# A change to a kernel

A Trainium2 kernel in Tile. Each change is traced through the code before it is run; then its result is given, and at the end why.

## The inputs

From the reference program:

~~~python
D_MODEL = 1024
BATCH = 1
SEQ = 512
DEPTH = 1
PLE_DIM = 256
DA_HEADS = 8
DA_HEAD_DIM = 64
DA_V_DIM = 2 * DA_HEAD_DIM
DA_QK_WIDTH = DA_HEADS * 2 * DA_HEAD_DIM
DA_V_WIDTH = DA_HEADS * DA_V_DIM
GDN_QK_HEADS = 8
GDN_V_HEADS = 16
GDN_K_DIM = 128
GDN_V_DIM = 128
GDN_QK_WIDTH = GDN_QK_HEADS * GDN_K_DIM
GDN_V_WIDTH = GDN_V_HEADS * GDN_V_DIM
GDN_CONV_CH = 2 * GDN_QK_WIDTH + GDN_V_WIDTH
CONV_WIDTH = 4
CHUNK = 64
Q_BLOCK = 128
D_FF = 4 * D_MODEL
EPS = 1e-6
IN_SIZES = (DA_QK_WIDTH, DA_QK_WIDTH, DA_V_WIDTH, GDN_CONV_CH, GDN_V_WIDTH, GDN_V_HEADS, GDN_V_HEADS, D_MODEL, D_MODEL)
IN_WIDTH = sum(IN_SIZES)
kernel_name = 'hybrid_diffattn_gdn_block'
~~~

The reference program's inputs, by name, type and shape:

~~~text
x: float32 [1, 512, 1024]
p: float32 [1, 1, 512, 256]
pre_mix_norm: float32 [1, 1024]
w_in: float32 [1, 1024, 11296]
conv_w: float32 [1, 4, 4096]
lambda_q1: float32 [1, 64]
lambda_k1: float32 [1, 64]
lambda_q2: float32 [1, 64]
lambda_k2: float32 [1, 64]
da_sub_norm: float32 [1, 128]
gdn_a_log: float32 [1, 16]
gdn_dt_bias: float32 [1, 16]
gdn_out_norm: float32 [1, 128]
w_branch_a: float32 [1, 1024, 1024]
w_branch_b: float32 [1, 2048, 1024]
w_out: float32 [1, 1024, 1024]
post_mix_norm: float32 [1, 1024]
pre_mlp_norm: float32 [1, 1024]
w_up: float32 [1, 1024, 4096]
w_down: float32 [1, 4096, 1024]
post_mlp_norm: float32 [1, 1024]
w_ple: float32 [1, 256, 1024]
w_ple_gate: float32 [1, 1024, 1024]
ple_norm: float32 [1, 1024]
~~~

## The kernel

This version passes the check below. Parts that the changes do not touch are left out, as marked.

~~~python
import math
from contextlib import ExitStack
import concourse.bass as bass
import concourse.tile as tile
from concourse import mybir
from concourse._compat import with_exitstack
F32 = mybir.dt.float32
F32R = mybir.dt.float32r
I32 = mybir.dt.int32
AF = mybir.ActivationFunctionType
ALU = mybir.AluOpType
AX = mybir.AxisListType
PSUM = bass.MemoryType.PSUM
DRAM = bass.MemoryType.DRAM
T = 512
D = 1024
KD = D // 128
NC = T // 128
FF = 4096
EPS = 1e-6
NEG = -1.0e30
C_ID, C_TRI, C_MJI, C_MQK, C_IDT = (128 * i for i in range(5))
C_NM = C_IDT + 128
C_W = C_NM + 1
G_MIX, G_PMIX, G_MLP, G_PMLP, G_PLE = (8 * i for i in range(5))
G_SUB, G_OUT, G_CONV = 40, 41, 42
G_W = 42 + 128
@with_exitstack
def hybrid_block(ctx, tc, xT, pT, w1, wba, wa, wb, wo, wup, wdn, wple, wpg, vecs, rows, consts, out):
    nc = tc.nc
    V, S, PE, G = nc.vector, nc.scalar, nc.tensor, nc.gpsimd
    mult, add, sub, mx = ALU.mult, ALU.add, ALU.subtract, ALU.max
    def pool_(name, **k):
        return tc.tile_pool(name=name, reuse_waits="tile", **k)
    const = ctx.enter_context(pool_("const", bufs=1))
    wpool = ctx.enter_context(pool_("wpool", bufs=2))
    sc = ctx.enter_context(pool_("sc", bufs=1))
    dram = ctx.enter_context(tc.tile_pool(name="dram", bufs=1, space=DRAM))
    pd = ctx.enter_context(tc.tile_pool(name="pd", bufs=3, space=PSUM))
    pa = ctx.enter_context(tc.tile_pool(name="pa", bufs=1, space=PSUM))
    pb = ctx.enter_context(tc.tile_pool(name="pb", bufs=2, space=PSUM))
    pt = ctx.enter_context(tc.tile_pool(name="pt", bufs=2, space=PSUM))
    upool_ = pool_("upool", bufs=1, side="right")
    upool = upool_.__enter__()
    C = const.tile([128, C_W], F32, name="C")
    vec = const.tile([128, G_W], F32, name="vec")
    row = const.tile([128, 288], F32, name="row")
    ones = const.tile([128, 128], F32, name="ones")
# ... lines 49 to 55 left out
    def bc(ap, shape, axis):
        return ap.unsqueeze(axis).broadcast_to(shape)
    spent = [0.0]
    def mm(ps, lhsT, rhs, start=True, stop=True, **k):
        n = 1
        for i in rhs.shape[1:]:
            n *= i
        spent[0] += max(n / 2200.0, 0.025) if rhs.dtype == F32R else n / (1170.0 if k else 585.0)
        PE.matmul(ps, lhsT=lhsT, rhs=rhs, start=start, stop=stop, **k)
    def transpose(ps, src):
        mm(ps, src, ident, is_transpose=True)
    def rsqrt(pool, r, x, n):
        h = pool.tile([128, n], F32, name="nw_h")
        t = pool.tile([128, n], F32, name="nw_t")
        V.tensor_scalar(r.bitcast(I32), x.bitcast(I32), -0.5, 1597463007.0, op0=mult, op1=add)
        V.tensor_scalar(h, x, -0.5, None, op0=mult)
        for _ in range(3):
            V.tensor_tensor(t, r, r, op=mult)
            V.tensor_tensor(t, t, h, op=mult)
            V.scalar_tensor_tensor(r, in0=t, scalar=1.5, in1=r, op0=add, op1=mult)
    def split(hi, lo, src, eng=None):
        S.copy(hi, src)
        (eng or V).tensor_tensor(lo, src, hi.bitcast(F32), op=sub)
    def act(t):
        return [t[:, k] for k in range(t.shape[1])]
    def load_raw(src, kt):
        raw = wpool.tile([128, kt, 128], F32, name=f"raw{kt}", tag="raw", bufs=3)
        nc.sync.dma_start(raw, src)
        return raw
    def load_w(src, kt, lo=None, raw=None):
        if raw is None:
            raw = load_raw(src, kt)
        whi = wpool.tile([128, kt, 128], F32R, name=f"whi{kt}", tag="whi")
        wlo = wpool.tile([128, kt, 128], F32R, name=f"wlo{kt}", tag="wlo")
        if lo == "dma":
            S.copy(whi, raw)
            S.activation(wlo, whi.bitcast(F32), AF.Copy, scale=-1.0)
            nc.gpsimd.dma_start(wlo, raw, accum_op=add)
        else:
            split(whi, wlo, raw, lo)
        return whi, wlo
    def dense(ps, w, a, kt, sl=slice(0, T), k0=0, first=True, last=True):
        (wh, wl), (ah, al) = w, a
        for _ in dense_steps(ps, w, a, kt, sl, k0, first, last):
            pass
    def dense_steps(ps, w, a, kt, sl=slice(0, T), k0=0, first=True, last=True):
        (wh, wl), (ah, al) = w, a
        for k in range(kt):
            mm(ps, wh[:, k], ah[k0 + k][:, sl], start=first and k == 0, stop=False)
            mm(ps, wh[:, k], al[k0 + k][:, sl], start=False, stop=False)
            yield
        for k in range(kt):
            mm(ps, wl[:, k], ah[k0 + k][:, sl], start=False, stop=last and k == kt - 1)
            if k % 2:
                yield
    def norm_bc(pool, pp, sss, eps):
        n = sss[0].shape[1] // 128
        pss = pp.tile([128, n], F32, name="pss", tag="t")
# ... lines 114 to 116 left out
        ms = pool.tile([128, n], F32, name="nb_ms")
        r = pool.tile([128, n], F32, name="nb_r")
        V.tensor_scalar(ms, pss, 1.0 / D, eps, op0=mult, op1=add)
        rsqrt(pool, r, ms, n)
        dg = pool.tile([128, n, 128], F32, name="nb_dg")
        V.tensor_tensor(dg, bc(ident, [128, n, 128], 1), bc(r, [128, n, 128], 2), op=mult)
        psr = pp.tile([128, 128 * n], F32, name="psr", tag="t")
        PE.matmul(psr, lhsT=ones, rhs=dg.rearrange("p c j -> p (c j)"), start=True, stop=True)
        return psr
    def newdense(src, a, kt=KD, lo=None, raw=None):
        w = load_w(src, kt, lo, raw)
        ps = pd.tile([128, T], F32, name="ps")
        dense(ps, w, a, kt)
        return ps
    oa_d = dram.tile([8, 128, T], F32, name="oa_d")
    ob_d = dram.tile([16, 128, T], F32, name="ob_d")
    pp_d = dram.tile([KD, 128, T], F32, name="pp_d")
    g_d = dram.tile([16, 128, T], F32, name="g_d")
    u = (act(upool.tile([128, KD, T], F32R, name="u_hi")), act(upool.tile([128, KD, T], F32R, name="u_lo")))
    with pool_("pro", bufs=2) as pool:
        pr = pool.tile([128, 2, T], F32, name="pr", bufs=1)
        nc.sync.dma_start(pr, pT)
        raws = [load_raw(wple[d], 2) for d in range(2)]
        x = pool.tile([128, KD, T], F32, name="x", bufs=1)
# ... lines 141 to 144 left out
        ss = pool.tile([128, T], F32, name="ss", bufs=1)
        for k in range(KD):
            q = ss if k == 0 else pool.tile([128, T], F32, name="sq")
# ... lines 148 to 151 left out
        for k in range(KD):
            t = pool.tile([128, T], F32, name="ut")
            V.scalar_tensor_tensor(t, in0=psr, scalar=vec[:, G_MIX + k:G_MIX + k + 1], in1=x[:, k], op0=mult, op1=mult)
            split(u[0][k], u[1][k], t, V)
        ph = pool.tile([128, 2, T], F32R, name="p_hi", bufs=1)
        pl = pool.tile([128, 2, T], F32R, name="p_lo", bufs=1)
        split(ph, pl, pr)
        p2 = act(ph), act(pl)
        for d in range(KD):
            ps = newdense(wple[d], p2, 2, G, raw=raws[d] if d < 2 else None)
            pp = pool.tile([128, T], F32, name="pp")
# ... lines 163 to 165 left out
    NH = 16
    beta, eg, nbeg, edec, gc_t, egl = (sc.tile([128, NC, NH], F32, name=n) for n in ("beta", "eg", "nbeg", "edec", "gc_t", "egl"))
    nlam = sc.tile([128, 1], F32, name="nlam")
    cw = sc.tile([128, 32, 4], F32, name="cw")
    V.tensor_scalar(cw.rearrange("p a b -> p (a b)"), vec[:, G_CONV:G_CONV + 128], 0.5, None, op0=mult)
    gout = sc.tile([128, 1], F32, name="gout")
    V.tensor_scalar(gout, vec[:, G_OUT:G_OUT + 1], 0.5, None, op0=mult)
    lam0 = 0.8 - 0.6 * math.exp(0.0)
    gsub = sc.tile([128, 1], F32, name="gsub")
    V.tensor_scalar(gsub, vec[:, G_SUB:G_SUB + 1], 1.0 - lam0, None, op0=mult)
    gcr_d = dram.tile([NH, T], F32, name="gcr_d")
    ber_d = dram.tile([NH, T], F32, name="ber_d")
    def scalars():
        with pool_("sct", bufs=1) as pool:
            raw = wpool.tile([128, KD, 32], F32, name="ba_raw", tag="raw", bufs=3)
            nc.sync.dma_start(raw, wba)
            wz = [wpool.tile([128, KD, 128], F32R, name="ba_" + n, tag=n) for n in ("whi", "wlo")]
# ... lines 183 to 185 left out
            ps = pd.tile([128, T], F32, name="ps")
            dense(ps, wz, u, KD)
            ba = pool.tile([128, T], F32, name="ba")
            S.copy(ba[:32], ps[:32])
            th = pool.tile([16, T], F32, name="th16")
# ... lines 191 to 193 left out
            pst = pb.tile([128, NC, 32], F32, name="pst", tag="b")
# ... lines 195 to 199 left out
            y, e, z, z2, p, g = (pool.tile(shp, F32, name=n) for n in ("sy", "se", "sz", "sz2", "sp", "sg"))
# ... lines 201 to 213 left out
            ea = pool.tile([128, 16], F32, name="ea")
# ... lines 215 to 217 left out
            psc = pb.tile([128, 2, NC, NH], F32, name="psc", tag="b")
# ... lines 219 to 226 left out
            psg = pb.tile([128, T], F32, name="psg", tag="b")
            for c in range(NC):
                PE.matmul(psg[:16, c * 128:(c + 1) * 128], lhsT=g[:, c], rhs=tri, start=True, stop=True)
            gcr = pool.tile([16, T], F32, name="gcr")
            S.copy(gcr, psg[:16])
            nc.sync.dma_start(gcr_d, gcr)
            ltmp = pool.tile([128, 64], F32, name="ltmp")
            ls = pool.tile([128, 2], F32, name="ls")
# ... lines 235 to 240 left out
    ld_d = dram.tile([8, 64, 256], F32, name="ld_d")
    ud_d = dram.tile([8, 32, 32, 32], F32, name="ud_d")
    bp_ = pool_("bp", bufs=1, side="right")
    bp = bp_.__enter__()
    TT = bp.tile([128, 8, 2, 32], F32, name="TT")
    TA = bp.tile([128, 8, 2, 32], F32, name="TA")
    Yx = bp.tile([128, 8, 2, 32], F32, name="Yx")
    Y6 = bp.tile([128, 8, 64], F32, name="Y6")
    T3 = bp.tile([128, 8, 32], F32, name="T3")
    Ye = bp.tile([128, 8, 2, 16], F32, name="Ye")
    Ubuf = [bp.tile([128, 8, 128], F32, name=f"U{i}") for i in range(2)]
# ... lines 252 to 261 left out
    ppool = ppool_.__enter__()
    done = set()
    chains = []
    URGENT = {"S": 120, "T": 120, "U": 120, "B": 120, "A": 60, "I": 0}
    clock = [0.0]
    def step(c):
# ... lines 268 to 270 left out
        with tc.high_priority(offset=URGENT[c[4][0]]):
            r = next(c[2], None)
        clock[0] += spent[0] - s0
        if r is None:
            chains.remove(c)
            done.add(c[4])
        else:
            r = r if isinstance(r, tuple) else (r,)
            c[0], c[1] = clock[0] + r[0], r[1:]
    def fill(units):
        units = list(units)
        ws = {}
        for i, (key, src, lo, then, *after) in enumerate(units):
            if any(m not in done for m in after):
                yield tuple(after)
            for j in range(i, min(i + 2, len(units))):
                if j not in ws:
                    ws[j] = load_w(units[j][1], KD, units[j][2])
            ps = pd.tile([128, T], F32, name="ps")
            for _ in dense_steps(ps, ws.pop(i), u, KD):
                yield ()
            then(ps)
            done.add(key)
    held = [()]
    def run(filler, until):
        while any(m not in done for m in until):
            open_ = [c for c in chains if all(m in done for m in c[1])]
            ready = [c for c in open_ if c[0] <= clock[0]]
            if ready:
                step(ready[0])
            elif held[0] is not None and all(m in done for m in held[0]):
                s0 = spent[0]
                held[0] = next(filler, None)
                clock[0] += spent[0] - s0
            else:
                clock[0] = min(c[0] for c in open_)
    def conv_silu(ps, dst, j):
        acc = ppool.tile([128, T], F32, name="acc", bufs=2)
        S.activation(acc, ps, AF.Identity, scale=cw[:, j, 3:4])
        for w in (2, 1, 0):
            s = 3 - w
            V.scalar_tensor_tensor(acc[:, s:], in0=ps[:, :T - s], scalar=cw[:, j, w:w + 1], in1=acc[:, s:], op0=mult, op1=add)
        S.activation(dst, acc, AF.Tanh)
        V.scalar_tensor_tensor(dst, in0=dst, scalar=1.0, in1=acc, op0=add, op1=mult)
    def lower(h):
        return "dma" if h else V
    st_ = {h: {} for h in range(8)}
    def key_tile(hk):
        def then(ps):
            st_[hk]["kq"] = kq = ppool.tile([128, 2, T], F32, name="kq")
            conv_silu(ps, kq[:, 0], 8 + hk)
        return ("K", hk), w1[24 + 8 + hk], lower(hk), then, ("kq_read", hk - 1)
    def query_tile(hk):
        return ("P", hk), w1[24 + hk], lower(hk), lambda ps: conv_silu(ps, st_[hk]["kq"][:, 1], hk)
    def value_tile(hk, i):
        def then(ps):
            vraw = st_[hk]["vraw", i] = ppool.tile([128, T], F32, name=f"vraw{i}")
            conv_silu(ps, vraw, 16 + 2 * hk + i)
        return ("V", hk, i), w1[24 + 16 + 2 * hk + i], lower(hk), then, ("v_read", hk - 1, i)
    def gate_tile(hk, i):
        def then(ps):
            th = bp.tile([128, T], F32, name="zth")
            S.activation(th, ps, AF.Tanh, scale=0.5)
            zs = st_[hk]["zs", i] = bp.tile([128, T], F32, name=f"zs{i}", bufs=2)
            V.scalar_tensor_tensor(zs, in0=th, scalar=1.0, in1=ps, op0=add, op1=mult)
        return ("Z", hk, i), w1[56 + 2 * hk + i], "dma", then, ("B", hk - 2)
    def gdn_a(hk):
        d = st_[hk]
        kq = d["kq"]
        ss = gpool.tile([128, 2, NC], F32, name="gss")
        def squares(ps, n):
            for c in range(NC):
                junk = gpool.tile([128, 128], F32, name="junk")
                S.activation(junk, ps[:, c], AF.Square, accum_out=ss[:, n, c:c + 1])
        psk = pa.tile([128, NC, 128], F32, name="psk", tag="a")
        for c in range(NC):
            transpose(psk[:, c], kq[:, 0, c * 128:(c + 1) * 128])
        squares(psk, 0)
        kt = d["kt"] = bp.tile([128, NC, 128], F32, name="kt", bufs=2)
        S.copy(kt, psk)
        kqh, kql = d["kqs"] = [bp.tile([128, 2, T], F32R, name=f"kq{n}", bufs=2) for n in "hl"]
        for n in range(2):
            split(kqh[:, n], kql[:, n], kq[:, n], V if n == 0 else G)
        dts = gpool.tile([128, 2, NC, 128], F32, name="dt")
        bds = gpool.tile([128, 2, NC, 128], F32, name="bB")
        for i in range(2):
            hv = 2 * hk + i
            nc.sync.dma_start(dts[:, i], gcr_d[hv:hv + 1, :].rearrange("o (c i) -> o c i", c=NC).broadcast_to([128, NC, 128]))
            nc.sync.dma_start(bds[:, i], ber_d[hv:hv + 1, :].rearrange("o (c i) -> o c i", c=NC).broadcast_to([128, NC, 128]))
            for c in range(NC):
                V.scalar_tensor_tensor(dts[:, i, c], in0=dts[:, i, c], scalar=gc_t[:, c, hv:hv + 1], in1=mji, op0=sub, op1=add)
            S.activation(dts[:, i], dts[:, i], AF.Exp)
            G.tensor_tensor(bds[:, i], bds[:, i], dts[:, i], op=mult)
        yield 4.0
        psq = pa.tile([128, NC, 128], F32, name="psq", tag="a")
        for c in range(NC):
            transpose(psq[:, c], kq[:, 1, c * 128:(c + 1) * 128])
        done.add(("kq_read", hk))
        squares(psq, 1)
        r2 = d["r2"] = bp.tile([128, NC], F32, name="r2k", bufs=2)
        eq = d["eq"] = bp.tile([128, NC], F32, name="eq", bufs=2)
        edr = d["edr"] = bp.tile([128, 2, NC], F32, name="edr", bufs=2)
        V.tensor_scalar(ss[:, 0], ss[:, 0], EPS, None, op0=add)
        V.reciprocal(r2, ss[:, 0])
        hs = slice(2 * hk, 2 * hk + 2)
        V.tensor_tensor(edr, edec[:, :, hs].rearrange("p c i -> p i c"), bc(r2, [128, 2, NC], 1), op=mult)
        yield 5.0, ("B_read", hk - 2)
        B = d["B"] = bp.tile([128, 2, NC, 128], F32, name="B", bufs=2)
        intra = d["intra"] = bp.tile([128, 2, NC, 128], F32, name="intra", bufs=2)
        for cc in range(2):
            psx = pa.tile([128, 2, 2, 128], F32, name="psx", tag="a")
            for c in range(2):
                c0 = (2 * cc + c) * 128
                ch = slice(c0, c0 + 128)
                mm(psx[:, c], kqh[:, 0, ch], kqh[:, :, ch], stop=False)
                mm(psx[:, c], kql[:, 0, ch], kqh[:, :, ch], start=False, stop=False)
                mm(psx[:, c], kqh[:, 0, ch], kql[:, :, ch], start=False)
            for c in range(2):
                ch = 2 * cc + c
                V.scalar_tensor_tensor(B[:, :, ch], in0=bc(psx[:, c, 0], [128, 2, 128], 1), scalar=r2[:, ch:ch + 1], in1=bds[:, :, ch], op0=mult, op1=mult)
            cs = slice(2 * cc, 2 * cc + 2)
            V.tensor_tensor(intra[:, :, cs], bc(psx[:, :, 1], [128, 2, 2, 128], 1), dts[:, :, cs], op=mult)
            if cc == 0:
                yield 3.0
        Bf = B.rearrange("p i c n -> p (i c) n")
        for b in range(8):
            bs = slice(16 * b, 16 * b + 16)
            dst = ld_d[hk].rearrange("(s e b) (r n) -> s b r e n", s=2, b=4, r=16)[b % 2, b // 2]
            nc.sync.dma_start(dst, Bf[bs, :, bs])
        rk = gpool.tile([128, NC], F32, name="rk")
        bir = gpool.tile([128, 2, NC], F32, name="bir")
        rsqrt(gpool, rk, ss[:, 0], NC)
        V.tensor_tensor(rk, rk, ss[:, 0], op=mult)
        V.tensor_tensor(bir, beta[:, :, hs].rearrange("p c i -> p i c"), bc(rk, [128, 2, NC], 1), op=mult)
        V.tensor_scalar(eq, ss[:, 1], EPS, 128.0 * EPS, op0=add, op1=mult)
        vb = d["vb"] = bp.tile([128, 2, NC, 128], F32, name="vb", bufs=2)
        for i in range(2):
            yield 3.0
            psv = pa.tile([128, NC, 128], F32, name="psv", tag="a")
            for c in range(NC):
                transpose(psv[:, c], d["vraw", i][:, c * 128:(c + 1) * 128])
            done.add(("v_read", hk, i))
            V.tensor_tensor(vb[:, i], psv, bc(bir[:, i], [128, NC, 128], 2), op=mult)
    def gdn_i(hk):
        d = st_[hk]
        L = gpool.tile([128, 16, 16], F32, name="L")
        for q in range(2):
            nc.sync.dma_start(L[64 * q:64 * q + 64].rearrange("p r n -> p (r n)"), ld_d[hk])
        Uq = gpool.tile([128, 8, 16], F32, name="Uq")
        tmp = gpool.tile([128, 128], F32, name="tmpq")
        V.tensor_copy(Uq.rearrange("p m r -> p (m r)"), idT)
        yield 8.0
        for j in range(15):
            m, r = j // 2 + 1, 15 - j
            tv = tmp[:, :r * m].rearrange("p (m r) -> p m r", m=m)
            V.tensor_tensor(tv, bc(L[:, j, j + 1:], [128, m, r], 1), bc(Uq[:, :m, j], [128, m, r], 2), op=mult)
            V.tensor_tensor(Uq[:, :m, j + 1:], Uq[:, :m, j + 1:], tv, op=sub)
            if j % 2:
                yield 1.4
        for q in range(2):
            for i in range(2):
                h16, p = slice(16 * i, 16 * i + 16), 64 * q + 32 * i
                nc.sync.dma_start(ud_d[hk][:, h16, h16].rearrange("p (m q) n -> p q m n", q=2)[:, q], Uq[p:p + 32])
        U = d["U"] = Ubuf[hk % 2]
        for b in range(4):
            nc.sync.dma_start(U[32 * b:32 * b + 32, :, 32 * b:32 * b + 32], ud_d[hk].rearrange("(e b) j n -> b j e n", b=4)[b])
    def gdn_u(hk):
        B, U = (st_[hk][n] for n in "BU")
        Bf = B.rearrange("p i c n -> p (i c) n")
        U4 = U.rearrange("p e (k n) -> p e k n", k=4)
        bq = b0, b1, b2, b3 = [slice(32 * i, 32 * i + 32) for i in range(4)]
        yield 18.0
        T16 = [TT[:, :, 0], TA[:, :, 1], TT[:, :, 1], T3]
        for i in range(4):
            V.transpose(T16[i][bq[i]], U4[bq[i], :, i])
        Y16 = [Ye[:, :, 0], Yx[:, :, 0, :16], Ye[:, :, 1], Yx[:, :, 1, :16]]
        yield 6.0
        psY16 = pb.tile([128, 8, 16], F32, name="psY16", tag="b")
        for e in range(8):
            for i in range(4):
                mm(psY16[bq[i], e], Bf[:, e, bq[i]], T16[i][:, e, :16])
        for i in range(4):
            if i % 2:
                S.activation(Y16[i][bq[i]], psY16[bq[i]], AF.Copy, scale=nm16[bq[i]])
            else:
                V.tensor_scalar(Y16[i][bq[i]], psY16[bq[i]], nm16[bq[i]], None, op0=mult)
        yield 2.0
        psU16 = pb.tile([128, 8, 16], F32, name="psU16", tag="b")
        for e in range(8):
            for i in range(4):
                mm(psU16[32 * i:32 * i + 16, e], Y16[i][:, e], U4[:, e, i, 16:])
        for i in range(4):
            (S.copy if i % 2 else V.tensor_copy)(U4[32 * i:32 * i + 16, :, i, 16:], psU16[32 * i:32 * i + 16])
        yield 2.0
        V.transpose(TT[b0, :, 0], U4[b0, :, 0])
        V.transpose(TT[b2, :, 1], U4[b2, :, 2])
        V.transpose(TA[b1, :, 1], U4[b1, :, 1])
        V.tensor_copy(TA[b0, :, 0], TT[b0, :, 0])
        yield 5.0
        psY = pb.tile([128, 8, 32], F32, name="psY", tag="b")
        for e in range(8):
            mm(psY[b1, e], Bf[:, e, b1], TT[:, e, 0])
            mm(psY[b3, e], Bf[:, e, b3], TT[:, e, 1])
        V.tensor_scalar(Yx[b1, :, 0], psY[b1], -1.0, None, op0=mult)
        S.activation(Yx[b3, :, 1], psY[b3], AF.Copy, scale=-1.0)
        yield 2.0
        psT = pb.tile([128, 8, 32], F32, name="psT", tag="b")
        for e in range(8):
            mm(psT[b1, e], U[:, e, b1], Yx[:, e, 0])
        V.tensor_copy(TA[b1, :, 0], psT[b1])
        psU = pb.tile([128, 8, 32], F32, name="psU", tag="b")
        for e in range(8):
            mm(psU[b0, e], Yx[:, e, 0], U4[:, e, 1])
            mm(psU[b2, e], Yx[:, e, 1], U4[:, e, 3])
        S.copy(U4[b0, :, 1], psU[b0])
        V.tensor_copy(U4[b2, :, 3], psU[b2])
        yield 2.0
        ps6 = pb.tile([128, 8, 64], F32, name="ps6", tag="b")
        for e in range(8):
            mm(ps6[64:, e], Bf[:, e, 64:], TA[:, e])
        done.add(("B_read", hk))
        S.activation(Y6[64:], ps6[64:], AF.Copy, scale=-1.0)
        yield 2.0
        ps7 = pb.tile([64, 8, 64], F32, name="ps7", tag="b")
        for e in range(8):
            mm(ps7[:, e], Y6[:, e], U[:, e, 64:128])
        V.tensor_copy(U[:64, :, 64:128], ps7)
        yield 2.0
    def gdn_s(hk):
        d = st_[hk]
        (kqh, kql), kt, vb, intra, U, r2, edr = (d[n] for n in ("kqs", "kt", "vb", "intra", "U", "r2", "edr"))
        o = d["o"] = [bp.tile([128, NC, 128], F32, name=f"o{i}") for i in range(2)]
        sso = d["sso"] = bp.tile([128, 2, NC], F32, name="sso")
        St = None
        for c in range(NC):
            c0 = c * 128
            if c:
                psS = pb.tile([128, 2, 2, 128], F32, name="psS", tag="b")
                ch = slice(c0, c0 + 128)
                for n in range(2):
                    mm(psS[:, n], kqh[:, n, ch], Sh, stop=False)
                    mm(psS[:, n], kql[:, n, ch], Sh, start=False, stop=False)
                    mm(psS[:, n], kqh[:, n, ch], Sl, start=False)
                X = bp.tile([128, 2, 128], F32, name="X")
                qs = bp.tile([128, 2, 128], F32, name="qs")
                for i in range(2):
                    hv = 2 * hk + i
                    V.scalar_tensor_tensor(X[:, i], in0=psS[:, 0, i], scalar=nbeg[:, c, hv:hv + 1], in1=vb[:, i, c], op0=mult, op1=add)
                for i in range(2):
                    hv = 2 * hk + i
                    S.activation(qs[:, i], psS[:, 1, i], AF.Identity, scale=eg[:, c, hv:hv + 1])
                xs = X
                yield 2.5
            else:
                xs = vb[:, :, 0]
            psV = pb.tile([128, 2, 128], F32, name="psV", tag="b")
            for i in range(2):
                mm(psV[:, i], U[:, 4 * i + c], xs[:, i])
            if c < NC - 1:
                vs = bp.tile([128, 2, 128], F32, name="vs")
                for i in range(2):
                    V.tensor_scalar(vs[:, i], psV[:, i], edr[:, i, c:c + 1], None, op0=mult)
            vn = bp.tile([128, 2, 128], F32, name="vn")
            S.activation(vn, psV, AF.Identity, scale=r2[:, c:c + 1])
            yield 2.5
            if c < NC - 1:
                psN = pb.tile([128, 2, 128], F32, name="psN", tag="b")
                mm(psN, kt[:, c], vs)
                Sn = bp.tile([128, 2, 128], F32, name="Sn", bufs=2)
                if c:
                    for i in range(2):
                        hv = 2 * hk + i
                        V.scalar_tensor_tensor(Sn[:, i], in0=St[:, i], scalar=egl[:, c, hv:hv + 1], in1=psN[:, i], op0=mult, op1=add)
                else:
                    V.tensor_copy(Sn, psN)
                St = Sn
                Sh, Sl = (bp.tile([128, 2, 128], F32R, name=f"S{n}") for n in "hl")
                split(Sh, Sl, St)
            psO = pb.tile([128, 2, 128], F32, name="psO", tag="b")
            for i in range(2):
                mm(psO[:, i], intra[:, i, c], vn[:, i])
            for i in range(2):
                if c:
                    V.tensor_tensor(o[i][:, c], psO[:, i], qs[:, i], op=add)
                else:
                    V.tensor_copy(o[i][:, c], psO[:, i])
                junk = bp.tile([128, 128], F32, name="bjunk")
                S.activation(junk, o[i][:, c], AF.Square, accum_out=sso[:, i, c:c + 1])
            if c < NC - 1:
                yield 3.0
    def gdn_n(hk):
        d = st_.pop(hk)
        o, sso, eq = (d[n] for n in ("o", "sso", "eq"))
        rt = bp.tile([128, 2, NC], F32, name="rt")
        V.scalar_tensor_tensor(sso, in0=sso, scalar=1.0 / 128.0, in1=bc(eq, [128, 2, NC], 1), op0=mult, op1=add)
        rsqrt(bp, rt.rearrange("p a c -> p (a c)"), sso.rearrange("p a c -> p (a c)"), 2 * NC)
        for i in range(2):
            V.tensor_tensor(o[i], o[i], bc(rt[:, i], [128, NC, 128], 2), op=mult)
        yield 11.0
        for i in range(2):
            zs = d["zs", i]
            psoT = pb.tile([128, T], F32, name="psoT", tag="b")
            for c in range(NC):
                transpose(psoT[:, c * 128:(c + 1) * 128], o[i][:, c])
            V.scalar_tensor_tensor(zs, in0=psoT, scalar=gout, in1=zs, op0=mult, op1=mult)
            nc.sync.dma_start(ob_d[2 * hk + i], zs)
    at_ = {h: {} for h in range(8)}
    top, bot = slice(0, 64), slice(64, 128)
    def aq_tile(h):
        def then(ps):
            q = at_[h]["q"] = [apool.tile([128, T], F32R, name=f"q{s}", bufs=2) for s in range(2)]
            for s, hi, lo in ((0, top, bot), (1, bot, top)):
                S.activation(q[s][hi], ps[hi], AF.Copy, scale=0.125)
                V.scalar_tensor_tensor(q[s][lo], in0=ps[hi], scalar=0.125, in1=q[s][hi].bitcast(F32), op0=mult, op1=sub)
        return ("aq", h), w1[h], lower(h), then, ("T", h - 2)
    def ak_tile(h):
        def then(ps):
            kh = at_[h]["kh"] = [apool.tile([128, T], F32R, name=f"k{s}") for s in range(2)]
            kl = at_[h]["kl"] = [apool.tile([128, T], F32R, name=f"kl{s}") for s in range(2)]
            for s, hi, lo in ((0, top, bot), (1, bot, top)):
                S.copy(kh[s][hi], ps[hi])
                S.copy(kh[s][lo], ps[hi])
                V.tensor_tensor(kl[s][hi], ps[hi], kh[s][hi].bitcast(F32), op=sub)
                S.copy(kl[s][lo], kl[s][hi].bitcast(F32))
        return ("ak", h), w1[8 + h], lower(h), then, ("k_read", h - 1)
    def av_tile(h):
        def then(ps):
            vT = at_[h]["vT"] = apool.tile([128, T], F32, name="vT")
            S.copy(vT, ps)
        return ("av", h), w1[16 + h], lower(h), then, ("av_read", h - 1)
    def attn(h):
        d = at_.pop(h)
        q, kh, kl, vT = (d[n] for n in ("q", "kh", "kl", "vT"))
        yield 1.5
        psv = pt.tile([128, NC, 128], F32, name="psav", tag="t")
        for c in range(NC):
            transpose(psv[:, c], vT[:, c * 128:(c + 1) * 128])
        done.add(("av_read", h))
        vt = apool.tile([128, NC, 128], F32, name="vt", tag="vt")
        S.copy(vt, psv)
        oo = apool.tile([128, NC, 128], F32, name="oo")
        sso = apool.tile([128, NC], F32, name="asso")
        l2 = apool.tile([128, NC], F32, name="l2")
        yield 1.5
        for b in range(NC):
            n = (b + 1) * 128
            st = apool.tile([128, 4], F32, name="st", bufs=3)
            ws = []
            for s in range(2):
                pss = pt.tile([128, T], F32, name="psat", tag="t")
                m, bs = max(n, 256), slice(b * 128, n)
                mm(pss[:, :m], q[s][:, bs], kh[s][:, :m], stop=False)
                mm(pss[:, :m], q[s][:, bs], kl[s][:, :m], start=False)
                V.tensor_tensor(pss[:, b * 128:n], pss[:, b * 128:n], mqk, op=add)
                V.tensor_reduce(st[:, s:s + 1], pss[:, :n], axis=AX.X, op=mx, negate=True)
                w = apool.tile([128, T], F32, name="aw", bufs=3)
                S.activation(w[:, :n], pss[:, :n], AF.Exp, bias=st[:, s:s + 1], accum_out=st[:, 2 + s:3 + s])
                ws.append(w)
            if b == NC - 1:
                done.add(("k_read", h))
            rr = apool.tile([128, 1], F32, name="rr", bufs=3)
            V.reciprocal(rr, st[:, 3:4])
            V.scalar_tensor_tensor(rr, in0=rr, scalar=st[:, 2:3], in1=nlam, op0=mult, op1=mult)
            V.tensor_scalar(l2[:, b:b + 1], st[:, 2:3], st[:, 2:3], EPS, op0=mult, op1=mult)
            V.scalar_tensor_tensor(ws[0][:, :n], in0=ws[1][:, :n], scalar=rr, in1=ws[0][:, :n], op0=mult, op1=add)
            yield 6.0 + 0.5 * b
            psa = pt.tile([128, NC, 128], F32, name="psaT", tag="t")
            for kb in range(b + 1):
                transpose(psa[:, kb], ws[0][:, kb * 128:(kb + 1) * 128])
            aT = apool.tile([128, NC, 128], F32, name="aT", bufs=2)
            S.copy(aT[:, :b + 1], psa[:, :b + 1])
            yield 1.5
            pso = pt.tile([128, 128], F32, name="psao", tag="t")
            for kb in range(b + 1):
                mm(pso, aT[:, kb], vt[:, kb], start=kb == 0, stop=kb == b)
            V.tensor_copy(oo[:, b], pso)
            junk = apool.tile([128, 128], F32, name="ajunk")
            S.activation(junk, oo[:, b], AF.Square, accum_out=sso[:, b:b + 1])
            if b < NC - 1:
                yield 2.5
        V.scalar_tensor_tensor(sso, in0=sso, scalar=1.0 / 128.0, in1=l2, op0=mult, op1=add)
        rt = apool.tile([128, NC], F32, name="art")
        rsqrt(apool, rt, sso, NC)
        V.tensor_tensor(oo, oo, bc(rt, [128, NC, 128], 2), op=mult)
        yield 9.0
        psoT = pt.tile([128, T], F32, name="psaoT", tag="t")
        for c in range(NC):
            transpose(psoT[:, c * 128:(c + 1) * 128], oo[:, c])
        of = apool.tile([128, T], F32, name="of", tag="vt")
        S.activation(of, psoT, AF.Identity, scale=gsub)
        nc.sync.dma_start(oa_d[h], of)
    def branch_gate(n):
        def then(ps):
            th = bp.tile([128, T], F32, name="gth", tag="zth")
            S.activation(th, ps, AF.Tanh, scale=0.5)
            nc.sync.dma_start(g_d[n], th)
        return ("G", n), w1[72 + n], V, then
    def units():
        for h in range(-1, 8):
            if h < 7:
                yield key_tile(h + 1)
                yield query_tile(h + 1)
                for i in range(2):
                    yield value_tile(h + 1, i)
                yield aq_tile(h + 1)
            if h >= 0:
                yield gate_tile(h, 0)
                yield gate_tile(h, 1)
            if h < 7:
                yield ak_tile(h + 1)
                yield av_tile(h + 1)
        for n in range(16):
            yield branch_gate(n)
    done |= {(n, -1) for n in ("kq_read", "B_read", "k_read", "av_read", "B", "T", "A", "I", "U")} | {("B_read", -2)}
    done |= {("v_read", -1, i) for i in range(2)} | {(n, -2) for n in "BT"}
    for h in range(8):
        chains.append([0.0, (("Z", h, 1), ("S", h)), gdn_n, h, ("B", h)])
        chains.append([0.0, (("U", h), ("B", h - 1)), gdn_s, h, ("S", h)])
        chains.append([0.0, (("I", h), ("U", h - 1)), gdn_u, h, ("U", h)])
        chains.append([0.0, (("av", h), ("T", h - 1)), attn, h, ("T", h)])
        chains.append([0.0, (("V", h, 1), ("A", h - 1)), gdn_a, h, ("A", h)])
        chains.append([0.0, (("A", h), ("I", h - 1)), gdn_i, h, ("I", h)])
    manual = tc.manual_schedule(engines={PE.engine})
    manual.__enter__()
    filler = fill(units())
    run(filler, [("T", 7), ("I", 7)])
    ppool_.__exit__(None, None, None)
    gpool_.__exit__(None, None, None)
    apool_.__exit__(None, None, None)
    mp_ = pool_("mp", bufs=1)
    mp = mp_.__enter__()
    def branch(pool, src, order, rp, tag, bufs):
        tl = {}
        for k in order:
            tl[k] = [pool.tile([128, 2, T], F32R, name=f"br{n}{k}") for n in "hl"]
        for k in sorted(order):
            raw = rp.tile([128, 2, T], F32, name="ot", tag=tag, bufs=bufs)
            nc.sync.dma_start(raw, src[2 * k:2 * k + 2].rearrange("k p t -> p k t"))
            split(*tl[k], raw)
        return [[tl[k // 2][n][:, k % 2] for k in range(2 * len(order))] for n in range(2)]
    with pool_("oap", bufs=1) as pool:
        a2 = branch(mp, oa_d, range(4), pool, "ot", 2)
    run(filler, [("B", 7), ("G", 15)])
    manual.__exit__(None, None, None)
    bp_.__exit__(None, None, None)
    upool_.__exit__(None, None, None)
    H = T // 2
    hp = ctx.enter_context(pool_("hp", bufs=1, side="right"))
    h = hp.tile([128, KD, T], F32, name="h")
    gt_ = pool_("gt", bufs=1)
    gt = gt_.__enter__()
    def gate(n):
        th = gt.tile([128, T], F32, name="gt", bufs=3)
        nc.sync.dma_start(th, g_d[n])
        return th
    with pool_("obp", bufs=1, side="right") as pool:
        b2 = branch(pool, ob_d, [*range(4, 8), *range(4)], pool, "ot", 2)
        m = []
        for d in range(KD):
            m.append(gt.tile([128, T], F32, name=f"m{d}"))
            V.scalar_tensor_tensor(m[d], in0=gate(d), scalar=1.0, in1=newdense(wa[d], a2), op0=add, op1=mult)
        mg = a2
        for d in range(KD):
            ps = pd.tile([128, T], F32, name="ps")
            dense(ps, load_w(wb[d, :, 0:8], 8), b2, 8, last=False)
            th = gate(KD + d)
            dense(ps, load_w(wb[d, :, 8:16], 8), b2, 8, k0=8, first=False)
            V.scalar_tensor_tensor(th, in0=th, scalar=1.0, in1=ps, op0=add, op1=mult)
            V.tensor_tensor(m[d], m[d], th, op=add)
            split(mg[0][d], mg[1][d], m[d])
    gt_.__exit__(None, None, None)
    halves = [slice(0, H), slice(H, T)]
    u2p_ = pool_("u2p", bufs=1, side="right")
    u2p = u2p_.__enter__()
    r2 = u2p.tile([128, T], F32, name="r2")
    u2 = (act(u2p.tile([128, KD, T], F32R, name="u2_hi")), act(u2p.tile([128, KD, T], F32R, name="u2_lo")))
    def load_keep(pool, src, kt, tag, bufs, eng=None):
        hi = pool.tile([128, kt, 128], F32R, name=tag + "h", bufs=bufs)
        lo = pool.tile([128, kt, 128], F32R, name=tag + "l", bufs=bufs)
        for k in range(0, kt, 8):
            split(hi[:, k:k + 8], lo[:, k:k + 8], load_raw(src[:, k:k + 8], 8), eng)
        return hi, lo
    def square_sum(ss, src, d, eng=V, pool=hp):
        q = ss if d == 0 else pool.tile([128, H], F32, name="sq", bufs=2)
        S.activation(q, src, AF.Square)
        if d:
            eng.tensor_tensor(ss, ss, q, op=add)
    def new_ss():
        return hp.tile([128, H], F32, name="ss", bufs=5)
    def residual(sl, psr, g, y, then, adds=(V,), pool=hp, bufs=2):
        for d in range(KD):
            r = h[:, d, sl]
            if y is h:
                r = hp.tile([128, H], F32, name="xr", bufs=2)
                nc.sync.dma_start(r, xT[:, d, sl])
            t = pool.tile([128, H], F32, name="ht", bufs=bufs)
            V.scalar_tensor_tensor(t, in0=psr, scalar=vec[:, g + d:g + d + 1], in1=y[:, d, sl], op0=mult, op1=mult)
            adds[d % len(adds)].tensor_tensor(h[:, d, sl], r, t, op=add)
            then(d)
    NO, NS = 6, 5
    wx_ = pool_("wo", bufs=1)
    wx = wx_.__enter__()
    sss = [new_ss(), new_ss()]
    def mix_out(d, sl, ps, ss):
        S.copy(h[:, d, sl], ps)
        square_sum(ss, ps, d)
    for d in range(KD - NO):
        ps = newdense(wo[d], mg)
        for sl, ss in zip(halves, sss):
            mix_out(d, sl, ps[:, sl], ss)
    s2s = [[new_ss(), new_ss()] for _ in range(2)]
    def mix_pass(n):
        for d in range(KD - NO, KD):
            ps = pd.tile([128, T], F32, name="ps")
            dense(ps[:, :H], wos[d - KD + NO], mg, KD, halves[n])
            mix_out(d, halves[n], ps[:, :H], sss[n])
        return norm_bc(hp, pt, [sss[n]], 4.0 * EPS)
    def mix_add(n, psr):
        sl = halves[n]
        def then(d):
            square_sum(s2s[n][d % 2], h[:, d, sl], d // 2, (G, V)[d % 2], wx)
            gd = vec[:, G_MLP + d:G_MLP + d + 1]
            S.activation(u2[0][d][:, sl], h[:, d, sl], AF.Identity, scale=gd)
            V.scalar_tensor_tensor(u2[1][d][:, sl], in0=h[:, d, sl], scalar=gd, in1=u2[0][d][:, sl].bitcast(F32), op0=mult, op1=sub)
        residual(sl, psr, G_PMIX, h, then)
    def norm2(n):
        S.copy(r2[:, halves[n]], norm_bc(hp, pt, s2s[n], EPS))
    wos = [load_keep(wx, wo[d], KD, "wo", NO) for d in range(KD - NO, KD)]
    wu_ = pool_("wu", bufs=1, side="right")
    wu = wu_.__enter__()
    wus = [load_w(wup[f], KD) for f in range(2)] + [load_keep(wu, wup[f], KD, "wu", NS - 2) for f in range(2, NS)]
    psr0 = mix_pass(0)
    psr1 = mix_pass(1)
    mix_add(0, psr0)
    norm2(0)
    mix_add(1, psr1)
    wx_.__exit__(None, None, None)
    mp_.__exit__(None, None, None)
    hid_ = pool_("hid", bufs=1)
    hidp = hid_.__enter__()
    hid = (act(hidp.tile([128, 16, T], F32R, name="hid_hi")), act(hidp.tile([128, 16, T], F32R, name="hid_lo")))
    def up(f, w, sl):
        n = sl.stop - sl.start
        ps = pd.tile([128, T], F32, name="ps")
        dense(ps[:, :n], w, u2, KD, sl)
        r = u2p.tile([128, T], F32, name="mr", bufs=2)
        V.scalar_tensor_tensor(r[:, :n], in0=ps[:, :n], scalar=0.0, in1=r2[:, sl], op0=mx, op1=mult)
        S.activation(hid[0][f][:, sl], r[:, :n], AF.Square)
        G.tensor_tensor(r[:, :n], r[:, :n], r[:, :n], op=mult)
        (V if n == T else G).tensor_tensor(hid[1][f][:, sl], r[:, :n], hid[0][f][:, sl].bitcast(F32), op=sub)
    for sl in halves:
        for f in range(NS):
            up(f, wus[f], sl)
        if sl is halves[0]:
            norm2(1)
    wu_.__exit__(None, None, None)
    yp_ = pool_("yp", bufs=1)
    yp = yp_.__enter__()
    y = yp.tile([128, KD, T], F32, name="y")
    for f in range(NS, 16):
        up(f, load_w(wup[f], KD, None), slice(0, T))
    for d in range(KD):
        ps = pd.tile([128, T], F32, name="ps")
# ... lines 834 to 839 left out
    ND, NG = 2, 4
# ... lines 841 to 843 left out
    def down_out(d, sl, ps, ss):
        V.tensor_tensor(y[:, d, sl], ps, y[:, d, sl], op=add)
        square_sum(ss, y[:, d, sl], d)
    for d in range(KD - ND):
        ps = pd.tile([128, T], F32, name="ps")
# ... lines 849 to 855 left out
    h2 = (act(pl.tile([128, KD, T], F32R, name="h_hi")), act(pl.tile([128, KD, T], F32R, name="h_lo")))
    def down_pass(n):
        for d in range(KD - ND, KD):
            ps = pd.tile([128, T], F32, name="ps")
            dense(ps[:, :H], wds[d - KD + ND], hid, 16, halves[n])
            down_out(d, halves[n], ps[:, :H], sss[n])
        return norm_bc(hp, pt, [sss[n]], EPS)
    def down_add(n, psr):
        sl = halves[n]
        residual(sl, psr, G_PMLP, y, lambda d: split(h2[0][d][:, sl], h2[1][d][:, sl], h[:, d, sl], G))
# ... lines 866 to 879 left out
    e = wx.tile([128, KD, T], F32, name="e")
    pp = wx.tile([128, KD, T], F32, name="pph")
    for d in range(KD):
        nc.sync.dma_start(pp[:, d], pp_d[d])
    for sl in halves:
        ss = new_ss()
        for d in range(KD):
            ps = pd.tile([128, T], F32, name="ps")
            dense(ps[:, :H], wgs[d], h2, KD, sl)
            th = wx.tile([128, H], F32, name="pth", bufs=2)
# ... lines 890 to 892 left out
        def then(d):
            if d % 2:
                nc.sync.dma_start(out[:, d - 1:d + 1, sl], h[:, d - 1:d + 1, sl])
# ... lines 896 to 915 left out
    def tiles(w):
        k, n = w.shape
        return np.ascontiguousarray(w.reshape(k // 128, 128, n // 128, 128).transpose(2, 1, 0, 3))
    def chans(a):
        return np.ascontiguousarray(a.T.reshape(-1, 128, T).transpose(1, 0, 2))
# ... lines 921 to 942 left out
def kernel(**inputs):
# ... lines 944 to 948 left out
    args = [nc.dram_tensor(n, a.shape, mybir.dt.from_np(a.dtype), kind="ExternalInput").ap() for n, a in arrays.items()]
    out = nc.dram_tensor("out", (128, KD, T), F32, kind="ExternalOutput").ap()
# ... lines 951 to 956 left out
~~~

## The check

Each version is built for the chip and then run in the instruction-level simulator with its race detector on. The run must end, and the outputs must be finite and agree with the reference within bounds. A version can fail by a data race, a semaphore race, a deadlock, NaN or inf, wrong values, a read of memory that it has not written, or a refusal by the build. The simulator fills memory that was never written with NaN and refuses most reads of bytes that still belong to an earlier tile. Tile gives a tile its slot at its first write; tiles of one tag take their slots in the order in which the code first writes them, while other ready work may be reordered; a deadlock over slots is found when the kernel is built.

## Change 1, to the kernel above

~~~diff
--- before.py
+++ after.py
@@ -454,14 +454,14 @@
                 S.activation(Y16[i][bq[i]], psY16[bq[i]], AF.Copy, scale=nm16[bq[i]])
             else:
                 V.tensor_scalar(Y16[i][bq[i]], psY16[bq[i]], nm16[bq[i]], None, op0=mult)
-        yield 2.0
+        yield 3.0
         psU16 = pb.tile([128, 8, 16], F32, name="psU16", tag="b")
         for e in range(8):
             for i in range(4):
                 mm(psU16[32 * i:32 * i + 16, e], Y16[i][:, e], U4[:, e, i, 16:])
         for i in range(4):
             (S.copy if i % 2 else V.tensor_copy)(U4[32 * i:32 * i + 16, :, i, 16:], psU16[32 * i:32 * i + 16])
-        yield 2.0
+        yield 3.0
         V.transpose(TT[b0, :, 0], U4[b0, :, 0])
         V.transpose(TT[b2, :, 1], U4[b2, :, 2])
         V.transpose(TA[b1, :, 1], U4[b1, :, 1])
@@ -473,7 +473,7 @@
             mm(psY[b3, e], Bf[:, e, b3], TT[:, e, 1])
         V.tensor_scalar(Yx[b1, :, 0], psY[b1], -1.0, None, op0=mult)
         S.activation(Yx[b3, :, 1], psY[b3], AF.Copy, scale=-1.0)
-        yield 2.0
+        yield 3.0
         psT = pb.tile([128, 8, 32], F32, name="psT", tag="b")
         for e in range(8):
             mm(psT[b1, e], U[:, e, b1], Yx[:, e, 0])
@@ -484,18 +484,18 @@
             mm(psU[b2, e], Yx[:, e, 1], U4[:, e, 3])
         S.copy(U4[b0, :, 1], psU[b0])
         V.tensor_copy(U4[b2, :, 3], psU[b2])
-        yield 2.0
+        yield 3.0
         ps6 = pb.tile([128, 8, 64], F32, name="ps6", tag="b")
         for e in range(8):
             mm(ps6[64:, e], Bf[:, e, 64:], TA[:, e])
         done.add(("B_read", hk))
         S.activation(Y6[64:], ps6[64:], AF.Copy, scale=-1.0)
-        yield 2.0
+        yield 3.0
         ps7 = pb.tile([64, 8, 64], F32, name="ps7", tag="b")
         for e in range(8):
             mm(ps7[:, e], Y6[:, e], U[:, e, 64:128])
         V.tensor_copy(U[:64, :, 64:128], ps7)
-        yield 2.0
+        yield 3.0
     def gdn_s(hk):
         d = st_[hk]
         (kqh, kql), kt, vb, intra, U, r2, edr = (d[n] for n in ("kqs", "kt", "vb", "intra", "U", "r2", "edr"))
@@ -520,7 +520,7 @@
                     hv = 2 * hk + i
                     S.activation(qs[:, i], psS[:, 1, i], AF.Identity, scale=eg[:, c, hv:hv + 1])
                 xs = X
-                yield 2.5
+                yield 4.0
             else:
                 xs = vb[:, :, 0]
             psV = pb.tile([128, 2, 128], F32, name="psV", tag="b")
@@ -532,7 +532,7 @@
                     V.tensor_scalar(vs[:, i], psV[:, i], edr[:, i, c:c + 1], None, op0=mult)
             vn = bp.tile([128, 2, 128], F32, name="vn")
             S.activation(vn, psV, AF.Identity, scale=r2[:, c:c + 1])
-            yield 2.5
+            yield 4.0
             if c < NC - 1:
                 psN = pb.tile([128, 2, 128], F32, name="psN", tag="b")
                 mm(psN, kt[:, c], vs)
@@ -557,7 +557,7 @@
                 junk = bp.tile([128, 128], F32, name="bjunk")
                 S.activation(junk, o[i][:, c], AF.Square, accum_out=sso[:, i, c:c + 1])
             if c < NC - 1:
-                yield 3.0
+                yield 4.5
     def gdn_n(hk):
         d = st_.pop(hk)
         o, sso, eq = (d[n] for n in ("o", "sso", "eq"))
@@ -566,7 +566,7 @@
         rsqrt(bp, rt.rearrange("p a c -> p (a c)"), sso.rearrange("p a c -> p (a c)"), 2 * NC)
         for i in range(2):
             V.tensor_tensor(o[i], o[i], bc(rt[:, i], [128, NC, 128], 2), op=mult)
-        yield 11.0
+        yield 12.0
         for i in range(2):
             zs = d["zs", i]
             psoT = pb.tile([128, T], F32, name="psoT", tag="b")
@@ -633,13 +633,13 @@
             V.scalar_tensor_tensor(rr, in0=rr, scalar=st[:, 2:3], in1=nlam, op0=mult, op1=mult)
             V.tensor_scalar(l2[:, b:b + 1], st[:, 2:3], st[:, 2:3], EPS, op0=mult, op1=mult)
             V.scalar_tensor_tensor(ws[0][:, :n], in0=ws[1][:, :n], scalar=rr, in1=ws[0][:, :n], op0=mult, op1=add)
-            yield 6.0 + 0.5 * b
+            yield 7.0 + 0.5 * b
             psa = pt.tile([128, NC, 128], F32, name="psaT", tag="t")
             for kb in range(b + 1):
                 transpose(psa[:, kb], ws[0][:, kb * 128:(kb + 1) * 128])
             aT = apool.tile([128, NC, 128], F32, name="aT", bufs=2)
             S.copy(aT[:, :b + 1], psa[:, :b + 1])
-            yield 1.5
+            yield 2.5
             pso = pt.tile([128, 128], F32, name="psao", tag="t")
             for kb in range(b + 1):
                 mm(pso, aT[:, kb], vt[:, kb], start=kb == 0, stop=kb == b)
@@ -676,10 +676,12 @@
             if h >= 0:
                 yield gate_tile(h, 0)
                 yield gate_tile(h, 1)
+            if h == 0:
+                yield branch_gate(0)
             if h < 7:
                 yield ak_tile(h + 1)
                 yield av_tile(h + 1)
-        for n in range(16):
+        for n in range(1, 16):
             yield branch_gate(n)
     done |= {(n, -1) for n in ("kq_read", "B_read", "k_read", "av_read", "B", "T", "A", "I", "U")} | {("B_read", -2)}
     done |= {("v_read", -1, i) for i in range(2)} | {(n, -2) for n in "BT"}
~~~

### Trace

**Step 1, the diff in order.**
- `gdn_u`: six `yield 2.0` become 3.0. PSUM tag "b" steps; no tile changes.
- `gdn_s`: the two `yield 2.5` become 4.0, and `yield 3.0` becomes 4.5. Tag "b", reads of `kt`, `kqs`, `vb`, `intra`, `U`.
- `gdn_n`: 11.0 becomes 12.0.
- `attn`: `6.0 + 0.5 * b` becomes `7.0 + 0.5 * b`, and 1.5 becomes 2.5. Tag "t".
- `units`: `branch_gate(0)` moves to h == 0, after the two gate tiles; the tail loop starts at 1. Tags "ps", "zth", "whi", "wlo", "raw"; DRAM `g_d[0]`.

**Step 2, the moved gate tile.** It writes `th` (tag "zth", one slot) by ScalarE, then a DMA stores it in `g_d[0]`. The next "zth" tile is `gate_tile(1, 0)`, later in the filler; its write waits for that store, and no PE work depends on the store in reverse. `w1[72 + 0]` is the same slice, key ("G", 0) is still added, and `g_d[0]` is read only in `gate`, much later. One `ps` from three slots is used, as for any unit. Nothing is lost here, except that the filler gets 5.6 us longer before `key_tile(2)`.

**Step 3, what the delays control.** The yields are numbers for `clock`; they emit no wait. They decide in which order chains and filler emit code, and under `manual_schedule(engines={PE.engine})` that is the PE's order. Tiles that one chain or the filler writes and another chain reads in a later step therefore need either an explicit key or enough delay, wherever a PE instruction waits on the new write and would otherwise stand ahead of PE work that must finish before the old slot is released. Keys exist for `kq`, `vraw`, `B`, `zs`, `q`, `k`, `vT` (`kq_read`, `v_read`, `B_read`, `("B", hk - 2)`, `("T", h - 2)`, `k_read`, `av_read`). PSUM tiles of tags "a", "b" and "t" are written and evacuated inside one step.

**Step 4, tiles without a key.** `kt`, `kqs`, `r2`, `edr`, `intra`, `vb` have bufs=2, are written by `gdn_a(hk)` and last read by `gdn_s(hk)`. `gdn_a(2)` starts on `("V", 2, 1), ("A", 1)`; its only later key is `("B_read", 0)`, which comes from `gdn_u(0)`. Nothing names ("S", 0). Does `gdn_s(0)` finish with `kt` before `gdn_a(2)` needs the slot? That must be counted.

**Step 5, PE costs.** A filler unit is 24 F32R matmuls of 512: 24 * 512 / 2200 = 5.585, in twelve parts of 0.465. `gdn_a`: transposes 16 * 0.109 = 1.75 plus 12 * 0.116 = 1.4, so 3.15. `gdn_u`: 5.7. `attn`: 6.7. In `gdn_s`, psS is 0.70, psV 0.44, psN and psO together 0.87. A ready chain starts at the next filler part, so each delay rounds up by about 0.2.

**Step 6, when head 0 reads `kt` for the last time, new code.**
- Four units: V(0,1) is done at about 22.8. `gdn_a(0)` has delays 4+5+3+3+3 = 18 and ends near 45.
- `gdn_i(0)`: 8 + 7 * 1.4, ends near 65.
- `gdn_u(0)`: 18+6+3+3+5+3+3+3+3 = 47, plus 5.7 and rounding: ends near 119.6.
- `gdn_s(0)`: psV at 119.6; c=0 psN at 124.3; c=1 psS 129.9, psV 134.8, psN 139.5; c=2 psS 145, psV 150, psN (`mm(psN, kt[:, c], vs)`) at about 154.7; c=3 psS about 160, psO about 170.
With every rounding dropped and no competing chain counted, the last `kt` read is still at about 148.

**Step 7, when `gdn_a(2)` starts, new code.** Units up to V(2,1): 7 (iteration -1) + 10 (iteration 0 with the branch gate) + 4 = 21, or 117.3, plus one part. Chain work by then: `gdn_a(0)` and `gdn_a(1)` 6.3, `attn(0)` 6.7, `gdn_u(0)` 5.7, the start of `attn(1)` about 1.3, `gdn_s(0)` about 2.5: 22.4. The start is near 140.

Could the filler stall and move that later? `ak_tile(1)` needs k_read(0), which `attn(0)` gives near 89, while the filler arrives near 94. The v_read(1) keys come near 88, before value(2). `aq_tile(2)`, which needs ("T", 0), comes after the value tiles. No stall is found.

**Step 8, the same count for the passing code.** Units 20: 111.7 + 0.5 + about 24.7 of chain work, start near 137; psq near 141. `gdn_u(0)` ends 6 earlier (113.6) and seven shorter delays of `gdn_s` save 10.5, so the last `kt` read is near 138, the last psS near 142 (first psx near 146), and the last psO near 149 (second psx near 150). The old numbers just fit, which agrees with its passing. The new ones add 16.5 us to the `kt` read and only about 3 to `gdn_a(2)`.

**Step 9, following the order to its end.** In the new PE order:
1. near 140: `transpose(psk[:, c], ...)` of head 2, then `S.copy(kt, psk)` into the third `kt` tile. With two slots it needs the slot of head 0's `kt`.
2. near 145, after `yield 4.0`: `transpose(psq[:, c], ...)`, tag "a", pool `pa` with bufs=1. It needs psk released, hence `S.copy(kt, psk)` done.
3. near 154.7: `mm(psN, kt[:, c], vs)` of head 0, c=2. It is an accessor of head 0's `kt`, whose release waits for it.

PE order puts 3 after 2; 2 waits for the copy in 1; the copy waits for 3. That is a cycle over slots. ScalarE or VectorE reordering cannot open it, since the PE order is fixed. The same holds for `kqs`: psx of head 2 (near 150) needs `kqh`, whose slot waits for head 0's psS at c=3 (near 160); and for `intra` at the second psx.

**Step 10, other places.** `Ubuf[hk % 2]` is not a slot; `gdn_i(2)` would write it near 182, after head 0's last psV near 166, so the values are not disturbed there. `attn` takes about 70 us per head; its `T`, `k_read` and `av_read` keys make the filler wait rather than break. `o` and `sso` are protected by `("B", h - 1)`. The new `gdn_n` delay touches only `zs`, which has its key.

**Step 11, omitted lines.** `step` has three unprinted lines, while its clock update is printed. The verdict uses the printed yields and keys, with a margin of several microseconds against rounding.

**Step 12, forecast.** The faults are one kind: a slot cycle between head 2's `gdn_a` and head 0's `gdn_s`, met first at `kt`. It is expected while building, before values matter. The moved branch gate adds too little filler time to offset it.

Verdict before the run: it deadlocks (chance of passing: 12 in 100).

### Result

The version deadlocked.

~~~text
DeadlockException: Deadlock detected!
Tile dt_3184 (needed by I-3186, InstDMACopy from kernel.py::358) is waiting for a slot of tag 'dt' (without tag= or offset=, a tile's tag is its name) of pool 'ga' (bufs=1); all of that tag's slots are held by dt_2073.
Tile bB_3185 (needed by I-3187, InstDMACopy from kernel.py::359) is waiting for a slot of tag 'bB' (without tag= or offset=, a tile's tag is its name) of pool 'ga' (bufs=1); all of that tag's slots are held by bB_2074.
Tile Uq_3550 (needed by I-3552, InstTensorCopy from kernel.py::421) is waiting for a slot of tag 'Uq' (without tag= or offset=, a tile's tag is its name) of pool 'ga' (bufs=1); all of that tag's slots are held by Uq_2459.
Tile kqh_2067 (needed by I-2069, InstTensorCopy from kernel.py::77) is waiting for a slot of tag 'kqh' (without tag= or offset=, a tile's tag is its name) of pool 'bp' (bufs=2); all of that tag's slots are held by kqh_1157, kqh_660.
Tile whi8_2296 (needed by I-2298, InstTensorCopy from kernel.py::91) is waiting for a slot of tag 'whi' of pool 'wpool' (bufs=2); all of that tag's slots are held by whi8_1991, whi8_2043.
Tile kt_2065 (needed by I-2066, InstTensorCopy from kernel.py::350) is waiting for a slot of tag 'kt' (without tag= or offset=, a tile's tag is its name) of pool 'bp' (bufs=2); all of that tag's slots are held by kt_1155, kt_658.
Tile r2k_2145 (needed by I-2149, InstReciprocal from kernel.py::374) is waiting for a slot of tag 'r2k' (without tag= or offset=, a tile's tag is its name) of pool 'bp' (bufs=2); all of that tag's slots are held by r2k_1223, r2k_715.
Tile psq_2132 (needed by I-2133, InstMatmult from kernel.py::64) is waiting for a slot of tag 'a' of pool 'pa' (bufs=1); all of that tag's slots are held by psk_2052.
Tile raw8_2683 (needed by I-2684, InstDMACopy from kernel.py::83) is waiting for a slot of tag 'raw' of pool 'wpool' (bufs=3); all of that tag's slots are held by raw8_2294, raw8_2427, raw8_2592.
[cut]
~~~

## Trying a fix

Step 9 found it: kt_2065 waits on slots held by kt_1155 and kt_658, kqh_2067 on kqh_1157 and kqh_660, and psq_2132 on psk_2052. Starting `gdn_a(h)` needs key ("S", h - 2), seeded for heads 0 and 1. It also orders reuse of `Ubuf[hk % 2]`.

~~~diff
--- before.py
+++ after.py
@@ -684,6 +684,6 @@
         for n in range(1, 16):
             yield branch_gate(n)
-    done |= {(n, -1) for n in ("kq_read", "B_read", "k_read", "av_read", "B", "T", "A", "I", "U")} | {("B_read", -2)}
-    done |= {("v_read", -1, i) for i in range(2)} | {(n, -2) for n in "BT"}
+    done |= {(n, -1) for n in ("kq_read", "B_read", "k_read", "av_read", "B", "T", "A", "I", "U", "S")} | {("B_read", -2)}
+    done |= {("v_read", -1, i) for i in range(2)} | {(n, -2) for n in "BTS"}
     for h in range(8):
         chains.append([0.0, (("Z", h, 1), ("S", h)), gdn_n, h, ("B", h)])
@@ -691,5 +691,5 @@
         chains.append([0.0, (("I", h), ("U", h - 1)), gdn_u, h, ("U", h)])
         chains.append([0.0, (("av", h), ("T", h - 1)), attn, h, ("T", h)])
-        chains.append([0.0, (("V", h, 1), ("A", h - 1)), gdn_a, h, ("A", h)])
+        chains.append([0.0, (("V", h, 1), ("A", h - 1), ("S", h - 2)), gdn_a, h, ("A", h)])
         chains.append([0.0, (("A", h), ("I", h - 1)), gdn_i, h, ("I", h)])
     manual = tc.manual_schedule(engines={PE.engine})
~~~

Every last PE read of `kt`, `kqs`, `intra` and `vb` two heads back then precedes the new head's first `psk` transpose, whatever the delays. The new risk is a cycle of keys: ("S", h - 2) needs ("U", h - 2) and ("B", h - 3), whose gate ("Z", h - 3, 1) precedes ("V", h, 1) in the filler, so none appears. No tile or slot is added. A second fault behind the shifted PE order remains possible. Chance of passing: 88 in 100.

The patched version passed the check.

The run confirms that the patched version builds and passes the check; it was not run on a chip. The patch cures the fault and keeps the longer delays and the moved branch gate. It gives up the overlap of a head's `gdn_a` with the end of `gdn_s` two heads earlier, somewhat more than the slots ask, since `psk` waits on none of them. The run does not test the `Ubuf` ordering alone. No other printed place needs mending.

## Why change 1 failed

By the code and the message, a yield only orders emission: where the PE order is fixed, a tile that one chain writes and another reads needs a `done` key, or delays that happen to fit, wherever a PE instruction waits on the new write and stands ahead of PE work that must finish before the old slot is released. Before the change no key named ("S", h - 2). Shorter delays alone protected these lines, with head 0's last `kt` read near 138 and head 2's psq near 141, by the trace's estimate.

On a chip. The build stops while the instructions are being ordered, so no program exists and nothing reaches a chip.

The trace in hindsight. Steps 4 and 9 hold, and step 9 decided it. The last sentence of step 10 is too narrow: the longer delay in `gdn_n` also comes before the transposes that read `o`, so it holds `o` longer as well as `zs`. The key ("B", h - 1) covers `o`, so the verdict is unchanged.

The recount agrees with steps 5 to 8: the `gdn_u` delays sum to 47, 21 filler units give 117.3, and seven delays lengthened by 1.5 plus six by 1.0 give 16.5. The result settles step 4's question whether `gdn_s(0)` finishes with `kt` in time: it does not. The message also lists `r2k`, the tag of the `r2` that step 4 named.

The clock times are estimates, and step 11 rests on unprinted lines of `step`. In the patched version none of step 9's three slot waits on head 0 can close a cycle, since the key puts all of head 0's `gdn_s` matmuls ahead of `gdn_a(2)` in PE order.

To carry over. When yield delays or filler units change in a kernel whose PE order is fixed by such a clock, list each tile written by one chain and read by another. Check that a `done` key covers the reading chain as many heads back as the tile has slots, which is two for `kt`; where none does, recount the last read against the first PE instruction that waits on the new write.
